# A change to a kernel

A Trainium2 kernel in raw Bass. Each change is traced through the code before it is run; then its result is given, and at the end why.

## The inputs

From the reference program:

~~~python
D_MODEL = 1024
BATCH = 1
SEQ = 1024
DEPTH = 1
N_MIXERS = 4
EPS = 1e-6
LN_EPS = 1e-5
CHUNK = 128
D_FF = 4 * D_MODEL
GM_WIDTH = 2 * D_MODEL
GM_GROUPS = 8
GM_GDIM = GM_WIDTH // GM_GROUPS
S5_WIDTH = D_MODEL
S5_GROUP = 16
S5_GROUPS = S5_WIDTH // S5_GROUP
S5_STATE = 64
S5_DT_MIN = 1e-3
S5_DT_MAX = 1e-1
RET_HEADS = max(4, D_MODEL // 256)
RET_DK = D_MODEL // RET_HEADS
RET_DV = 2 * RET_DK
RET_QD = RET_HEADS * RET_DK
RET_VD = RET_HEADS * RET_DV
ROPE_BASE = 10000.0
SC_WIDTH = D_MODEL
CONV_WIDTH = 3
kernel_name = "interleaved_hybrid_gmlp_s5_retnet_shortconv"
~~~

The reference program's inputs, by name, type and shape:

~~~text
x: float32 [1, 1024, 1024]
norm1_g: float32 [1, 1024]
norm2_g: float32 [1, 1024]
mlp_w1: float32 [1, 1024, 4096]
mlp_w2: float32 [1, 4096, 1024]
final_g: float32 [1024]
a_w_in: float32 [1, 1024, 4096]
a_ln_g: float32 [1, 2048]
a_ws: float32 [1, 8, 128, 128]
a_bs: float32 [1, 8, 128]
a_w_out: float32 [1, 2048, 1024]
b_w_in: float32 [0, 1024, 1024]
b_log_dt: float32 [0, 64]
b_a_re: float32 [0, 64, 64]
b_a_im: float32 [0, 64, 64]
b_b_re: float32 [0, 64, 64, 16]
b_b_im: float32 [0, 64, 64, 16]
b_c_re: float32 [0, 64, 16, 64]
b_c_im: float32 [0, 64, 16, 64]
b_d: float32 [0, 1024]
b_w_glu: float32 [0, 1024, 2048]
c_w_in: float32 [0, 1024, 6144]
c_gn_g: float32 [0, 2048]
c_w_out: float32 [0, 2048, 1024]
d_w_in: float32 [0, 1024, 3072]
d_conv_w: float32 [0, 3, 1, 1024]
d_w_out: float32 [0, 1024, 1024]
~~~

## The kernel

This version passes the check below. Parts that the changes do not touch are left out, as marked.

~~~python
from contextlib import ExitStack
import concourse.bass as bass
from concourse import mybir
F32 = mybir.dt.float32
F32R = mybir.dt.float32r
ALU = mybir.AluOpType
ACT = mybir.ActivationFunctionType
P = 128
T = 1024
D = 1024
W = 2 * D
F = 4 * D
GROUPS = 8
NB = 512
MT = T // P
KT = D // P
JT = W // P
BANKS = 8
QT = NB // P
WARM_UP = 4
EPS = 1e-6
LN_EPS = 1e-5
SINGLES = 8
DOUBLES = 3
SUMMED = [2, 3, 4, 5, 6, 7]
S_SINGLE = ["a11", "a12", "s2", "s1", "s3", "s4", "a22"]
S_DOUBLE = ["a11", "s1", "s2", "s4", "s3", "a12", "a22"]
COMBOS = ["a12", "s2", "s1", "s3", "s4", "a22"]
REGIONS = ["a11", "a12", "a22", "s2", "s3", "s4", "s1"]
OUT_ORDER = [0, 1, 2, 4, 3, 5, 6, 7]
READY = [(0, 1), (2, 4), (3, 5, 6), (7,)]
BLOCKS = ["c11", "c22", "c12", "c21"]
CHAIN_START = {0, 1, 3}
CHAIN_START_DOUBLE = {0, 1, 5}
def kind(n):
    return "v" if n < 2 else "u" if n < 4 else "hid"
def slot(n, pos):
    return 7 * n + pos + (7 if n >= 4 else 0)
def slot_double(d, pos):
    return 28 + pos if d == 0 else 63 + 7 * (d - 1) + pos
def unit(n, pos, k):
    return 4 * (7 * n + pos) + k + (56 if n >= 4 else 0)
def unit_double(d, pos, k):
    return (112 if d == 0 else 280 + 56 * (d - 1)) + 8 * pos + k
def done(u):
    return u + 2
def t_sum(n, i):
    return 4 * n + i + 1 + (8 if n >= 4 else 0)
def t_sum_double(d, i):
    return (16 if d == 0 else 40 + 8 * (d - 1)) + i + 1
def acted_count(n, blk, m):
    i = BLOCKS.index(blk)
    return (12 * n if n < 4 else 48 + 16 * (n - 4)) + 4 * i + m + 1
def relu_count(n, blk, m):
    return 12 * (n - 4) + 4 * BLOCKS.index(blk) + m + 1
def block_piece(n, blk, m):
    return 16 * n + 4 * BLOCKS.index(blk) + m + 1
def norm_count(n, blk, m):
    return 16 * (n - 2) + 4 * ["c11", "c12", "c22", "c21"].index(blk) + m + 1
def s_sum(n, i):
    return 4 * SUMMED.index(n) + i + 1
def stored(s, n):
    return 16 * (SUMMED.index(n) + (0 if s in ("s1", "s2") and n > 3 else 1))
def places(n):
    odd = n in (1, 3, 4, 6)
    return {"b11": 2 if odd else 0, "b21": 3 if odd else 1, "b12": 0 if odd else 2, "b22": 1 if odd else 3}
def trunk(nc, x, norm1_g, norm2_g, mlp_w1, mlp_w2, final_g, a_w_in, a_ln_g, a_ws, a_bs, a_w_out, out):
# ... lines 68 to 74 left out
    with ExitStack() as ctx:
        def at(name, shape, offset, dt=F32):
            return nc.alloc_sbuf_tensor_at(name, shape, dt, offset=offset)
        def sem(name):
            return ctx.enter_context(nc.semaphore(name))
        BASE = 4224
        REGION = 16384
        HALF = 8192
# ... lines 83 to 87 left out
        def region(name):
            return BASE + REGION * REGIONS.index(name)
# ... lines 90 to 103 left out
        def view(offset, blocks):
            first = (offset - BASE) // 2048
            return memory[:, first:first + blocks, :]
# ... lines 107 to 128 left out
        def tiny(name, shape):
            size = 4
            for s in shape[1:]:
                size *= s
            t = at(name, shape, tiny_at[0])
            tiny_at[0] += (size + 31) // 32 * 32
            return t
# ... lines 136 to 158 left out
        ps = ctx.enter_context(nc.psum_tensor("banks", [P, BANKS, NB], F32))
        sums_dram = nc.dram_tensor("sums", [len(SUMMED), 7, P, QT * NB], F32).ap()
        v_dram = nc.dram_tensor("v_blocks", [2, 4, P, QT * NB], F32).ap()
        y_dram = nc.dram_tensor("y_blocks", [4, P, QT * NB], F32).ap()
        def sums_of(n, s):
            return sums_dram[SUMMED.index(n), REGIONS.index(s)].rearrange("p (k s) -> p k s", s=NB)
        def v_of(n, blk):
            return v_dram[n, BLOCKS.index(blk)].rearrange("p (k s) -> p k s", s=NB)
        def y_of(blk):
            return y_dram[BLOCKS.index(blk)].rearrange("p (k s) -> p k s", s=NB)
# ... lines 169 to 176 left out
        def weight_double(d, h, b):
            kb, fb = int(b[1]) - 1, int(b[2]) - 1
            source, first = (w_out_v, 8 * h) if d == 0 else (w2_v, 16 * (d - 1) + 8 * h)
            return source[:, first + 4 * kb:first + 4 * kb + 4, NB * fb:NB * (fb + 1)]
        def summed_of(d, h):
            return (2, 4, 6)[d] + h
# ... lines 183 to 211 left out
        s_summed = sem("s_summed")
# ... lines 213 to 236 left out
        def set_of(s):
            return range(4 * (s % 2), 4 * (s % 2) + 4)
        def chain_set(n):
            return set_of(slot(n, 0))
        def other_set(n):
            return set_of(slot(n, 1))
        def left_buffer(d, half):
            turn = half + (14 if d == 2 else 0)
            return turn % 3
        def left_index(d, half):
            b = left_buffer(d, half)
            if b == 2:
                return (region("a22") - BASE) // 2048
            return (q_at - BASE) // 2048 + 4 * ((0 if d == 0 else 2) + b)
        def right_index(pos):
            place = {0: "s2", 1: "s2", 2: "s1", 3: "s4", 4: "s3", 5: "s2", 6: "s1"}[pos]
            return (region(place) - BASE) // 2048
        def left_first(d, pos, k):
            return left_buffer(d, 2 * pos + k // 4) == 2
        def pair_of(d, pos, k):
            i = left_index(d, 2 * pos + k // 4) + k % 4
            j = right_index(pos) + k
            i, j = min(i, j), max(i, j)
            return memory[:, i:j + 1:j - i, :]
        Y_FINAL = {"c12": 3, "c22": 4, "c11": 5, "c21": 6}
        def filled(eng, what, bank):
            eng.wait_ge(full[bank], fill[what, bank] + 1)
        def emptied(eng, what, bank):
            eng.wait_ge(drained[bank], fill[what, bank] + 1)
        def y_final(eng, blk):
            for bank in set_of(slot_double(0, Y_FINAL[blk])):
                emptied(eng, ("double", 0, Y_FINAL[blk]), bank)
        def combo_high_count(n, s):
            return (10 if n == 4 else 0) + 4 + COMBOS.index(s) + 1
        def combo_low_count(n, s):
            return (10 if n == 4 else 0) + 4 + COMBOS.index(s) + 1
        block = ctx.enter_context(nc.Block())
        @block.tensor
        def _(pe):
            def begin_fill(what, bank):
                fill[what, bank] = fills[bank]
                if fills[bank]:
                    pe.wait_ge(drained[bank], fills[bank])
                fills[bank] += 1
            def products(bank, stat_high, stat_low, mov_high, mov_low, start, stop, begins):
# ... lines 282 to 285 left out
                nc.tensor.matmul(ps[:, bank, :], stat_high, mov_low, start=False, stop=False, skip_group_check=True)
                last = nc.tensor.matmul(ps[:, bank, :], stat_low, mov_high, start=False, stop=stop,
                                        skip_group_check=True)
                if stop:
                    last.then_inc(full[bank], 1)
            def single_unit(n, pos, k):
                s = S_SINGLE[pos]
# ... lines 293 to 310 left out
                        products(bank, ring_high[e][:, c], ring_low[e][:, c], high[s][:, k, :], low[s][:, k, :],
                                 start, stop, m == 0)
            def double_unit(d, pos, k):
                pe.wait_ge(low_done, unit_double(d, pos, k) + 1)
                e = (k + 2) % 4
                left, right = (0, 1) if left_first(d, pos, k) else (1, 0)
                for m in range(4):
                    bank = set_of(slot_double(d, pos))[m]
                    if k == 0:
                        begin_fill(("double", d, pos), bank)
                    c = slice(m * P, (m + 1) * P)
                    products(bank, pair_high[e][:, left, c], pair_low[e][:, left, c],
                             pair_high[e][:, right, :], pair_low[e][:, right, :],
                             k == 0 and pos in CHAIN_START_DOUBLE, k == 7, m == 0)
            def last_units():
                for m in range(4):
                    bank = set_of(slot_double(2, 6))[m]
                    c = slice(m * P, (m + 1) * P)
                    for k in range(4, 8):
                        if m == 0:
                            pe.wait_ge(low_done, unit_double(2, 6, k) + 1)
                        e = (k + 2) % 4
                        left, right = (0, 1) if left_first(2, 6, k) else (1, 0)
                        products(bank, pair_high[e][:, left, c], pair_low[e][:, left, c],
                                 pair_high[e][:, right, :], pair_low[e][:, right, :], False, k == 7, m == 0)
            def mini(n, blk):
                held = rows[:, 4:8, 0:NB] if blk == "c12" else spare
                banks = chain_set(n) if blk == "c21" else other_set(n)
                fb = int(blk[2]) - 1
                pe.wait_ge(normed, norm_count(n, blk, 3))
                for m in range(4):
                    begin_fill(("mini", n, blk), banks[m])
                    g = 4 * (n - 2) + 2 * fb + m // 2
                    for c in range(4):
                        mm = nc.tensor.matmul(ps[:, banks[m], c * P:(c + 1) * P], held[:, c, m * P:(m + 1) * P],
                                              ws_t[:, g, :], start=True, stop=True)
                    mm.then_inc(full[banks[m]], 1)
            def warm(count):
                for _ in range(count):
                    nc.tensor.matmul(ps[:, 0, 0:P], ident[:, :], ident[:, :], start=True, stop=True)
            def first_turn():
                for k in range(4):
                    begin_fill(("turn", 0, "a11"), 4 + k)
                for c in range(4):
                    pe.wait_ge(x_scaled, c + 1)
                    for k in range(4):
                        tr = nc.tensor.transpose(ps[:, 4 + k, c * P:(c + 1) * P], rows[:, c, k * P:(k + 1) * P],
                                                 ident[:, :])
                        if c == 3:
                            tr.then_inc(full[4 + k], 1)
                    warm(3 if c < 3 else 5)
            def turn(n, blk, banks):
                tb, kb = int(blk[1]) - 1, int(blk[2]) - 1
                if n == 0:
                    pe.wait_ge(x_scaled if kb == 0 else x_scaled_b, 4 * tb + 4)
                else:
                    kb = 1 - kb
                    name = f"c{tb + 1}{kb + 1}"
                    y_final(pe, name)
                for k in range(4):
                    begin_fill(("turn", n, blk), banks[k])
                    f = (4 * kb + k) * P
                    for c in range(4):
                        tr = nc.tensor.transpose(ps[:, banks[k], c * P:(c + 1) * P],
                                                 rows[:, 4 * tb + c, f:f + P], ident[:, :])
                    tr.then_inc(full[banks[k]], 1)
            def single(n):
                for pos in range(7):
                    if pos == 3 and n == 1:
                        pe.wait_ge(ws_masked, 1)
                        for i in range(2):
                            bank = other_set(1)[2 + i]
                            begin_fill("ws", bank)
                            for c in range(4):
                                tr = nc.tensor.transpose(ps[:, bank, c * P:(c + 1) * P], ws_nat[:, 4 * i + c, :],
                                                         ident[:, :])
                            tr.then_inc(full[bank], 1)
                    for k in range(4):
                        single_unit(n, pos, k)
                        if n == 0 and pos == 0 and k > 0:
                            turn(0, {1: "a12", 2: "a21", 3: "a22"}[k], set_of(1))
                        if n == 4 and pos == 0 and k == 1:
                            turn(4, "a22", set_of(slot(4, 1)))
                        if pos == 4 and k == 1 and kind(n) == "u":
                            if n == 2:
                                for bank in other_set(1)[2:4]:
                                    emptied(pe, "ws", bank)
                            mini(n, "c11")
                        if pos == 0 and k == 2 and n == 3:
                            mini(2, "c21")
                        if pos == 6 and k == 1 and kind(n) == "u":
                            mini(n, "c22")
                if kind(n) == "u":
                    mini(n, "c12")
            def double(d):
                for pos in range(7):
                    if d == 0 and pos == 5:
                        turn(4, "a11", set_of(slot_double(0, 5)))
                    for k in range(4 if (d, pos) == (2, 6) else 8):
                        double_unit(d, pos, k)
                        if d == 0 and pos == 0 and k == 2:
                            mini(3, "c21")
                        if d == 0 and pos == 6 and k == 2:
                            turn(4, "a21", set_of(slot_double(0, 5)))
                        if d == 0 and pos == 6 and k == 5:
                            turn(4, "a12", set_of(slot_double(0, 5)))
            pe.wait_ge(ident_done, 1)
            warm(3 * WARM_UP)
            pe.wait_ge(gains_landed, 48)
            n_gains = 2 * KT + JT
            begin_fill("gains", 7)
            nc.tensor.transpose(ps[:, 7, 0:n_gains], gain_rows[:, :], ident[0:n_gains, 0:n_gains])\
              .then_inc(full[7], 1)
            warm(3)
            first_turn()
            for n in range(4):
                single(n)
            double(0)
            for n in range(4, 8):
                single(n)
            double(1)
            double(2)
            last_units()
        @block.sync
        def _(sp):
            counts = {}
            def load(key, dst, src, signal, name):
                counts[name] = counts.get(name, 0) + 16
                landed[key] = (signal, counts[name])
                sp.dma_start(dst, src).then_inc(signal, 16)
            def load_weight(n, b):
                i = places(n)["b11" if b == "b21 again" else b]
                load((b, n), quarter[i][:, :, :], weight(n, b[0:3]), quarter_landed[i], f"quarter{i}")
            pair_place = {"b11": pair_b11, "b12": pair_b12, "b22": pair_b22, "b21": pair_b11}
            pair_sem = {"b11": "b11", "b12": "b12", "b22": "b22", "b21": "b11"}
            def load_pair(d, b):
                for h in range(2):
                    load((b, d, h), pair_place[b][:, 4 * h:4 * h + 4, :], weight_double(d, h, b),
                         pair_landed[pair_sem[b], h], f"pair_{pair_sem[b]}_{h}")
            def load_left(d, half):
                pos, h = half // 2, half % 2
                n = summed_of(d, h)
                s = S_DOUBLE[pos]
                b = left_buffer(d, half)
                dst = left3 if b == 2 else quarter[(0 if d == 0 else 2) + b]
                signal = left3_landed if b == 2 else quarter_landed[(0 if d == 0 else 2) + b]
                name = "left3" if b == 2 else f"quarter{(0 if d == 0 else 2) + b}"
                sp.wait_ge(sum_stored[s], stored(s, n))
                load(("left", d, half), dst[:, :, :], sums_of(n, s), signal, name)
            def left_freed(d, half):
                if half >= 3:
                    old = half - 3
                    sp.wait_ge(low_done, unit_double(d, old // 2, 4 * (old % 2) + 3) + 1)
                elif d == 2:
                    old = half + 11
                    sp.wait_ge(low_done, unit_double(1, old // 2, 4 * (old % 2) + 3) + 1)
                elif half == 2:
                    n = 3 if d == 0 else 7
                    filled(sp, ("product", n, 6), set_of(slot(n, 6))[3])
                else:
                    n = 3 if d == 0 else 7
                    sp.wait_ge(low_done, unit(n, 4 + half, 3) + 1)
            def store_sum(n, s, src):
                sp.dma_start(sums_of(n, s), src).then_inc(sum_stored[s], 16)
            def block_ready(n, blk):
                if kind(n) == "u":
                    sp.wait_ge(gated, block_piece(n - 2, blk, 3))
                elif kind(n) == "v" and blk == "c21":
                    for bank in chain_set(n):
                        emptied(sp, ("product", n, 6), bank)
                else:
                    sp.wait_ge(acted, acted_count(n, blk, 3))
            def store_block(n, blk):
                block_ready(n, blk)
                if kind(n) == "v":
                    sp.dma_start(v_of(n, blk), block_of[blk]).then_inc(v_stored[blk], 16)
                else:
                    store_sum(n, {"c11": "a11", "c22": "a22", "c12": "a12"}[blk], block_of[blk])
            def store_s(n, i):
                s, src = [("s3", spare[:, :, :]), ("s1", block_of["c21"]), ("s2", block_of["c22"]),
                          ("s4", block_of["c12"])][i]
                sp.wait_ge(s_summed, s_sum(n, i))
                store_sum(n, s, src)
            def load_v(n, blk):
                held = n - 2
                sp.wait_ge(v_stored[blk], 16 * (held + 1))
                if blk == "c12":
                    load(("v", n, blk), block_of["c21"], v_of(held, blk), v12_landed, "v12")
                else:
                    load(("v", n, blk), spare[:, :, :], v_of(held, blk), spare_landed, "spare")
            def previous_rest(n):
                if n >= 0 and kind(n) == "u":
                    store_block(n, "c22")
                    store_block(n, "c12")
                if n >= 0 and kind(n) == "v":
                    store_block(n, "c21")
            def single(n):
                prev = n - 1 if n != 4 else -1
                previous_rest(prev)
                if prev in SUMMED:
                    store_s(prev, 0)
                if prev in SUMMED:
                    store_s(prev, 1)
                    store_s(prev, 2)
                if kind(n) == "u":
                    if prev in SUMMED:
                        sp.wait_ge(sum_stored["s3"], 16 * (SUMMED.index(prev) + 1))
                    load_v(n, "c11")
                if prev in SUMMED:
                    store_s(prev, 3)
                if kind(n) == "u":
                    if prev in SUMMED:
                        sp.wait_ge(sum_stored["s1"], stored("s1", prev))
                    else:
                        sp.wait_ge(v_stored["c21"], 16 * (prev + 1))
                        sp.wait_ge(ln_counted, block_piece(prev, "c21", 3))
                    load_v(n, "c12")
                sp.wait_ge(low_done, unit(n, 3, 3) + 1)
                load_weight(n, "b21 again")
                if n in (3, 7):
                    filled(sp, ("product", n, 2), set_of(slot(n, 2))[3])
                    load_pair(0 if n == 3 else 1, "b11")
                if kind(n) == "v" or kind(n) == "hid":
                    store_block(n, "c11")
                if kind(n) == "u":
                    for bank in other_set(n):
                        filled(sp, ("mini", n, "c11"), bank)
                    load_v(n, "c22")
                    store_block(n, "c11")
                if n not in (3, 7):
                    sp.wait_ge(low_done, unit(n, 4, 3) + 1)
                    load_weight(n + 1, "b11")
                    sp.wait_ge(t_summed, t_sum(n, 3))
                    load_weight(n + 1, "b12")
                    sp.wait_ge(low_done, unit(n, 5, 3) + 1)
                    load_weight(n + 1, "b21")
                else:
                    d = 0 if n == 3 else 1
                    left_freed(d, 0)
                    load_left(d, 0)
                    filled(sp, ("product", n, 4), set_of(slot(n, 4))[3])
                    load_pair(d, "b12")
                    left_freed(d, 1)
                    load_left(d, 1)
                if kind(n) != "u":
                    store_block(n, "c22")
                if n not in (3, 7):
                    sp.wait_ge(low_done, unit(n, 6, 3) + 1)
                    load_weight(n + 1, "b22")
                else:
                    filled(sp, ("product", n, 5), set_of(slot(n, 5))[3])
                    load_pair(d, "b22")
                if kind(n) != "u":
                    store_block(n, "c12")
                if kind(n) == "u":
                    for bank in other_set(n):
                        filled(sp, ("mini", n, "c22"), bank)
                    load_v(n, "c21")
            def load_rows(d, blk):
                load(("rows", d, blk), block_of[blk],
                     {"c11": x_v[:, 0:4, 0:NB], "c12": x_v[:, 0:4, NB:], "c21": x_v[:, 4:8, 0:NB],
                      "c22": x_v[:, 4:8, NB:]}[blk] if d == 0 else y_of(blk), rows_landed[blk], f"rows_{blk}")
            def double(d):
                def left(half):
                    left_freed(d, half)
                    load_left(d, half)
                if d < 2:
                    n = 3 if d == 0 else 7
                    last = 16 * (SUMMED.index(n) + 1)
                    previous_rest(n)
                    left(2)
                    store_s(n, 0)
                    sp.wait_ge(sum_stored["a11"], last)
                    if d == 1:
                        sp.wait_ge(y_stored["c11"], 16)
                    load_rows(d, "c11")
                    if d == 1:
                        store_s(n, 1)
                        left(3)
                    left(4)
                    if d == 1:
                        left(5)
                        store_s(n, 2)
                        store_s(n, 3)
                        left(6)
                    for blk, s in (("c22", "s2"), ("c21", "s1"), ("c12", "s4")):
                        if d == 0 and blk == "c12":
                            store_s(n, 3)
                        if d == 0 and blk != "c12":
                            sp.wait_ge(s_summed, s_sum(n, 2))
                        else:
                            sp.wait_ge(sum_stored[s], stored(s, n))
                        if d == 1:
                            sp.wait_ge(y_stored[blk], 16)
                        load_rows(d, blk)
                else:
                    left(2)
                    left(3)
                    left(4)
                    left(5)
                if d == 0:
                    for bank in chain_set(3):
                        filled(sp, ("mini", 3, "c21"), bank)
                    sp.dma_start(final_b[:, :], final_g.rearrange("(a d) -> a d", a=1).to_broadcast([P, D]))\
                      .then_inc(final_landed, 16)
                sp.wait_ge(low_done, unit_double(d, 1, 7) + 1)
                sp.wait_ge(t_summed, t_sum_double(d, 3))
                load_pair(d, "b21")
                if d != 1:
                    left(6)
                if d == 0:
                    sp.wait_ge(t_summed, t_sum(3, 3))
                    load_weight(4, "b11")
                    sp.wait_ge(low_done, unit(3, 6, 3) + 1)
                    load_weight(4, "b21")
                for half in (7, 8):
                    left(half)
                if d == 1:
                    sp.wait_ge(low_done, unit_double(1, 3, 7) + 1)
                    sp.wait_ge(t_summed, t_sum_double(1, 5))
                    load_pair(2, "b22")
                for half in (9, 10):
                    left(half)
                if d == 1:
                    sp.wait_ge(low_done, unit_double(1, 4, 7) + 1)
                    load_pair(2, "b12")
                if d == 0:
                    y_final(sp, "c12")
                    sp.dma_start(y_of("c12"), block_of["c12"]).then_inc(y_stored["c12"], 16)
                for half in (11, 12):
                    left(half)
                if d == 1:
                    sp.wait_ge(low_done, unit_double(1, 5, 7) + 1)
                    load_pair(2, "b11")
                    left_freed(2, 0)
                    load_left(2, 0)
                left(13)
                if d == 1:
                    left_freed(2, 1)
                    load_left(2, 1)
                if d == 0:
                    y_final(sp, "c22")
                    sp.dma_start(y_of("c22"), block_of["c22"]).then_inc(y_stored["c22"], 16)
                    y_final(sp, "c11")
                    sp.dma_start(y_of("c11"), block_of["c11"]).then_inc(y_stored["c11"], 16)
                    sp.wait_ge(low_done, unit_double(0, 6, 3) + 1)
                    load_weight(4, "b12")
                    sp.wait_ge(low_done, unit_double(0, 6, 7) + 1)
                    load_weight(4, "b22")
                    y_final(sp, "c21")
                    sp.dma_start(y_of("c21"), block_of["c21"]).then_inc(y_stored["c21"], 16)
            for m in range(4):
                sp.dma_start(rows[:, m], x_v[:, m]).then_inc(x_landed[m], 16)
            sp.dma_start(quarter[0][:, 0:1, :], weight(0, "b11")[:, 0:1, :]).then_inc(first_landed, 16)
            load(("b11", 0), quarter[0][:, 1:4, :], weight(0, "b11")[:, 1:4, :], quarter_landed[0], "quarter0")
            for m in range(4, MT):
                sp.dma_start(rows[:, m], x_v[:, m]).then_inc(x_landed[m], 16)
            load_weight(0, "b21")
            load_weight(0, "b12")
            load_weight(0, "b22")
            sp.dma_start(ws_nat[:, :, :], ws_v).then_inc(ws_landed, 16)
            sp.dma_start(bias[:, :, :].rearrange("p g t -> p (g t)"),
                         a_bs.rearrange("a g t -> a (g t)").to_broadcast([P, GROUPS * P])).then_inc(bias_landed, 16)
            for n in range(4):
                single(n)
            double(0)
            for n in range(4, 8):
                single(n)
            double(1)
            double(2)
            for i, m in enumerate(OUT_ORDER):
                sp.wait_ge(o_done, i + 1)
                sp.wait_ge(o_done_b, i + 1)
                sp.dma_start(out_v[:, m], rows[:, m]).then_inc(out_stored, 16)
            sp.wait_ge(out_stored, 16 * MT)
        @block.scalar
        def _(act):
            act.dma_start(gain_rows[0:KT, :], norm1_g.rearrange("a (k p) -> (a k) p", p=P)).then_inc(gains_landed, 16)
            act.dma_start(gain_rows[KT:2 * KT, :], norm2_g.rearrange("a (k p) -> (a k) p", p=P))\
               .then_inc(gains_landed, 16)
            act.dma_start(gain_rows[2 * KT:, :], a_ln_g.rearrange("a (k p) -> (a k) p", p=P)).then_inc(gains_landed, 16)
            def right_ready(n, pos):
                if pos in (0, 1, 5):
                    act.wait_ge(*landed[["b11", "b21", "", "", "", "b22"][pos], n])
                else:
                    act.wait_ge(t_summed, t_sum(n, {2: 1, 3: 0, 4: 2, 6: 3}[pos]))
            def right_place(n, pos):
                return quarter[places(n)[{0: "b11", 1: "b21", 2: "b21", 3: "b11", 4: "b12", 5: "b22", 6: "b21"}[pos]]]
            def split_high(n, pos, k):
# ... lines 700 to 717 left out
            def split_pair_high(d, pos, k):
# ... lines 719 to 723 left out
                else:
                    act.wait_ge(*landed["left", d, 2 * pos + h])
                if pos in (0, 3, 5):
                    act.wait_ge(*landed[["b11", "", "", "b22", "", "b21"][pos], d, h])
                else:
                    act.wait_ge(t_summed, t_sum_double(d, {1: 0, 2: 2, 4: 4, 6: 6}[pos] + h))
                j = 8 * pos + k
                last = 3 if d == 0 else 7
                if d < 2 and j < 2:
                    filled(act, ("product", last, 1), set_of(slot(last, 1))[3])
                elif d < 2 and j == 2:
                    act.wait_ge(unit_begun, done(u - 5))
                elif d < 2 and j == 3:
                    filled(act, ("product", last, 6), set_of(slot(last, 6))[3])
                elif k != 3:
                    act.wait_ge(unit_begun, done(u - 4))
# ... lines 740 to 744 left out
            def next_high(n, k):
                if n in (3, 7):
                    split_pair_high(0 if n == 3 else 1, 0, k)
                else:
                    split_high(n, 7, k)
# ... lines 750 to 760 left out
            def first_high(k):
                filled(act, ("turn", 0, "a11"), 4 + k)
                nc.scalar.activation(high["a11"][:, k, :], ps[:, 4 + k, :], ACT.Copy, scale=g1[:, k:k + 1])\
                  .then_inc(combo_high, 1)
            def high_a11(n, banks):
                for k in range(4):
                    emptied(act, ("turn", n, "a11"), banks[k])
                    nc.scalar.activation(high["a11"][:, k, :], raw_a11[:, k, :], ACT.Copy).then_inc(combo_high, 1)
# ... lines 769 to 962 left out
            def square_x(m):
                act.wait_ge(x_landed[m], 16)
                nc.scalar.activation((junk_a if m < 4 else junk_b)[:, m % 4, :], rows[:, m, :], ACT.Square,
                                     accum_out=x_sq[:, m:m + 1]).then_inc(x_squared, 1)
            def root_x(m):
                act.wait_ge(x_squared, m + 1)
                nc.scalar.activation(x_rms[:, m:m + 1], x_sq[:, m:m + 1], ACT.Sqrt, bias=eps[:, :], scale=1.0 / D)\
                  .then_inc(x_rooted, 1)
# ... lines 971 to 993 left out
            def finish_b(m):
                act.wait_ge(o_multiplied, m + 1)
                act.wait_ge(o_step, 3 if m < 4 else m)
                nc.scalar.activation(rows[:, m, NB:], rows[:, m, NB:], ACT.Copy, scale=o_rstd[:, m:m + 1])\
                  .then_inc(o_done_b, 1)
# ... lines 999 to 1008 left out
        def _(dve):
            def scale_x(m):
                c = slice(m, m + 1)
                dve.wait_ge(x_rooted, m + 1)
                nc.vector.reciprocal(x_rstd[:, c], x_rms[:, c]).then_inc(x_inverted, 1)
                dve.wait_ge(x_inverted, m + 1)
                nc.vector.tensor_scalar(rows[:, m, 0:NB], rows[:, m, 0:NB], x_rstd[:, c], None, ALU.mult)\
                  .then_inc(x_scaled, 1)
            def right_place(n, pos):
                return quarter[places(n)[{0: "b11", 1: "b21", 2: "b21", 3: "b11", 4: "b12", 5: "b22", 6: "b21"}[pos]]]
            def split_low(n, pos, k):
                if pos == 7:
                    n, pos = n + 1, 0
                dve.wait_ge(high_done, unit(n, pos, k) + 1)
                nc.vector.tensor_tensor(ring_low[k][:, :], right_place(n, pos)[:, k, :],
                                        ring_high[k][:, :].bitcast(F32), ALU.subtract).then_inc(low_done, 1)
            def split_pair_low(d, pos, k):
                if pos == 7:
                    d, pos = d + 1, 0
                e = (k + 2) % 4
                dve.wait_ge(high_done, unit_double(d, pos, k) + 1)
                nc.vector.tensor_tensor(pair_low[e][:, :, :], pair_of(d, pos, k), pair_high[e][:, :, :].bitcast(F32),
                                        ALU.subtract).then_inc(low_done, 1)
            def next_low(n, k):
                if n in (3, 7):
                    split_pair_low(0 if n == 3 else 1, 0, k)
                else:
                    split_low(n, 7, k)
# ... lines 1037 to 1055 left out
            def sum_t_double(d, i, h):
                c = slice(4 * h, 4 * h + 4)
                if i == 0:
                    dve.wait_ge(*landed["b11", d, h])
                    dve.wait_ge(*landed["b12", d, h])
                    dve.wait_ge(low_done, unit_double(d, 0, 4 * h + 3) + 1)
                    args = pair_b11[:, c], pair_b12[:, c], pair_b11[:, c]
                elif i == 1:
                    dve.wait_ge(*landed["b22", d, h])
                    dve.wait_ge(t_summed, t_sum_double(d, h))
                    args = pair_t2[:, c], pair_b22[:, c], pair_b11[:, c]
                elif i == 2:
                    dve.wait_ge(t_summed, t_sum_double(d, h))
                    args = pair_b12[:, c], pair_b22[:, c], pair_b12[:, c]
                else:
                    dve.wait_ge(*landed["b21", d, h])
                    dve.wait_ge(low_done, unit_double(d, 2, 4 * h + 3) + 1)
                    args = pair_t2[:, c], pair_b11[:, c], pair_t2[:, c]
                nc.vector.tensor_tensor(*args, ALU.subtract).then_inc(t_summed, 1)
            def first_low(k):
                dve.wait_ge(combo_high, k + 1)
                nc.vector.scalar_tensor_tensor(out=low["a11"][:, k, :], in0=ps[:, 4 + k, :], scalar=g1[:, k:k + 1],
                                               in1=high["a11"][:, k, :].bitcast(F32), op0=ALU.mult, op1=ALU.subtract)\
                  .then_inc(combo_low, 1)
            def evict_turned(blk, k):
                dst, f = (raw_a11, k) if blk == "a11" else (raw_a12, 4 + k)
                filled(dve, ("turn", 0, blk), 4 + k)
                if blk == "a11":
                    dve.wait_ge(combo_low, k + 1)
                nc.vector.tensor_scalar(dst[:, k, :], ps[:, 4 + k, :], g1[:, f:f + 1], None, ALU.mult)\
                  .then_inc(drained[4 + k], 1)
            def low_a11(n, k):
                dve.wait_ge(combo_high, (10 if n == 4 else 0) + k + 1)
                nc.vector.tensor_tensor(low["a11"][:, k, :], raw_a11[:, k, :], high["a11"][:, k, :].bitcast(F32),
                                        ALU.subtract).then_inc(combo_low, 1)
            def low_combo(n, s):
                dve.wait_ge(combo_high, combo_high_count(n, s))
                nc.vector.tensor_tensor(low[s][:, :, :], raw_of[s][:, :, :], high[s][:, :, :].bitcast(F32),
                                        ALU.subtract).then_inc(combo_low, 1)
# ... lines 1095 to 1126 left out
            ADD_TO = ["c11", "c22", "c12", "c12", "c22", "c11", "c21"]
            def add_rows(d, pos, steps=range(4)):
                blk = ADD_TO[pos]
                tb = int(blk[1]) - 1
                before = {3: (d, 2), 4: (d, 1), 5: (d, 0)}.get(pos)
                if before is None and d < 2:
                    dve.wait_ge(*landed["rows", d, blk])
                elif before is None:
                    before = d - 1, Y_FINAL[blk]
                for m in steps:
                    bank = set_of(slot_double(d, pos))[m]
                    filled(dve, ("double", d, pos), bank)
                    if before:
                        emptied(dve, ("double", *before), set_of(slot_double(*before))[m])
                    piece = block_of[blk][:, m, :]
                    if d == 0:
                        nc.vector.tensor_tensor(piece, ps[:, bank, :], piece, ALU.add).then_inc(drained[bank], 1)
                    else:
                        nc.vector.scalar_tensor_tensor(
                            out=piece, in0=ps[:, bank, :], scalar=y_r2[:, 4 * tb + m:4 * tb + m + 1], in1=piece,
                            op0=ALU.mult, op1=ALU.add).then_inc(drained[bank], 1)
# ... lines 1148 to 1180 left out
            def gate(n, blk):
                gate_sum(n, blk, 0)
                gate_sum(n, blk, 1)
                gate_product(n, blk, 0)
                gate_sum(n, blk, 2)
                gate_product(n, blk, 1)
                gate_sum(n, blk, 3)
                gate_product(n, blk, 2)
                gate_product(n, blk, 3)
            def sum_s(n, i):
                last = SUMMED.index(n)
                c = block_of
                if i == 0:
                    if kind(n) == "u":
                        dve.wait_ge(gated, block_piece(n - 2, "c21", 3))
                    else:
                        dve.wait_ge(acted, acted_count(n, "c21", 3))
                    if last:
                        dve.wait_ge(sum_stored["s3"], 16 * last)
                    args = spare[:, :, :], c["c11"], c["c21"], ALU.subtract
                elif i == 1 and n == 3:
                    dve.wait_ge(low_done, unit_double(0, 0, 3) + 1)
                    args = quarter[0][:, :, :], c["c21"], c["c22"], ALU.add
                elif i == 1:
                    args = c["c21"], c["c21"], c["c22"], ALU.add
                elif i == 2 and n == 3:
                    dve.wait_ge(low_done, unit_double(0, 1, 3) + 1)
                    dve.wait_ge(s_summed, s_sum(n, 0))
                    args = left3[:, :, :], c["c22"], spare[:, :, :], ALU.subtract
                elif i == 2:
                    dve.wait_ge(sum_stored["a22"], 16 * (last + 1))
                    dve.wait_ge(s_summed, s_sum(n, 0))
                    args = c["c22"], c["c22"], spare[:, :, :], ALU.subtract
                else:
                    dve.wait_ge(sum_stored["a12"], 16 * (last + 1))
                    dve.wait_ge(s_summed, s_sum(n, 2))
                    s2 = left3[:, :, :] if n == 3 else c["c22"]
                    args = c["c12"], c["c12"], s2, ALU.subtract
                nc.vector.tensor_tensor(*args).then_inc(s_summed, 1)
            def single(n):
# ... lines 1221 to 1246 left out
                    split_low(n, 1, 2)
                    split_low(n, 1, 3)
                sum_t(n, 1)
                split_low(n, 2, 0)
                if n in (0, 4):
                    low_combo(n, "s2")
                if summed:
                    sum_s(prev, 0)
                split_low(n, 2, 1)
                if n in (0, 4):
                    sum_combo(n, "s1")
                if summed:
                    sum_s(prev, 1)
                split_low(n, 2, 2)
                if summed:
                    sum_s(prev, 2)
                split_low(n, 2, 3)
                if n in (1, 2):
                    count_v(prev, "c21")
                if n == 2:
                    dve.wait_ge(ln_counted, 32)
                    for m in range(MT):
                        nc.vector.bn_aggr(ln_mv[:, m, :], ln_stats[:, m, :, :].rearrange("p a b -> p (a b)"))\
                          .then_inc(ln_step, 1)
                    dve.wait_ge(ln_step, MT)
                    nc.vector.tensor_scalar(ln_ve[:, :], ln_mv[:, :, 1], LN_EPS, None, ALU.add).then_inc(ln_step, 1)
                    dve.wait_ge(ln_rooted, 1)
                    nc.vector.reciprocal(ln_rstd[:, :], ln_std[:, :]).then_inc(ln_step, 1)
                    dve.wait_ge(ln_step, MT + 2)
                    nc.vector.scalar_tensor_tensor(out=ln_shift[:, :], in0=ln_mv[:, :, 0], scalar=-1.0,
                                                   in1=ln_rstd[:, :], op0=ALU.mult, op1=ALU.mult).then_inc(ln_step, 1)
                add_block(n, "c11")
                split_low(n, 3, 0)
                if n in (0, 4):
                    low_combo(n, "s1")
                split_low(n, 3, 1)
                if summed:
                    sum_s(prev, 3)
                split_low(n, 3, 2)
                sum_t(n, 2)
                split_low(n, 3, 3)
                if n == 1:
                    for i in range(2):
                        bank = other_set(1)[2 + i]
                        filled(dve, "ws", bank)
                        nc.vector.tensor_copy(ws_t[:, 4 * i:4 * i + 4, :],
                                              ps[:, bank, :].rearrange("p (g s) -> p g s", s=P))\
                          .then_inc(drained[bank], 1)
                if n == 2:
                    dve.wait_ge(bias_landed, 16)
                split_low(n, 4, 0)
                split_low(n, 4, 1)
                if n in (0, 4):
                    low_combo(n, "s3")
                    sum_combo(n, "s4")
                if n < 2:
                    count_v(n, "c11")
                split_low(n, 4, 2)
                split_low(n, 4, 3)
                split_low(n, 5, 0)
                split_low(n, 5, 1)
                if n in (0, 4):
                    low_combo(n, "s4")
                if kind(n) == "u":
                    gate(n, "c11")
                sum_t(n, 3)
                split_low(n, 5, 2)
                if kind(n) == "u":
                    for kept in (2, 3):
                        for bank in set_of(slot(n, kept)):
                            emptied(dve, ("product", n, kept), bank)
                    nc.vector.tensor_tensor(block_of["c12"], block_of["c12"], block_of["c22"], ALU.add)\
                      .then_inc(p5_added, 1)
                split_low(n, 5, 3)
                add_block(n, "c22")
                split_low(n, 6, 0)
                if n in (0, 4):
                    low_combo(n, "a22")
                split_low(n, 6, 1)
                split_low(n, 6, 2)
                split_low(n, 6, 3)
                add_block(n, "c12")
                next_low(n, 0)
                if n < 2:
                    count_v(n, "c22")
                next_low(n, 1)
                if kind(n) == "u":
                    gate(n, "c22")
                next_low(n, 2)
                if kind(n) == "u":
                    gate(n, "c12")
                next_low(n, 3)
                if n < 2:
                    count_v(n, "c12")
            def double(d):
                last = {0: 3, 1: 7}.get(d)
                if d == 0:
                    sum_t_double(d, 0, 0)
                    split_pair_low(d, 0, 4)
                    split_pair_low(d, 0, 5)
                    gate(3, "c21")
                    split_pair_low(d, 0, 6)
                    split_pair_low(d, 0, 7)
                    sum_t_double(d, 0, 1)
                    split_pair_low(d, 1, 0)
                    sum_s(3, 0)
                    sum_s(3, 1)
                    split_pair_low(d, 1, 1)
                    split_pair_low(d, 1, 2)
                    split_pair_low(d, 1, 3)
                elif d == 1:
                    sum_t_double(d, 0, 0)
                    split_pair_low(d, 0, 4)
                    sum_s(7, 0)
                    split_pair_low(d, 0, 5)
                    sum_s(7, 1)
                    split_pair_low(d, 0, 6)
                    split_pair_low(d, 0, 7)
                    sum_t_double(d, 0, 1)
                    for k in range(4):
                        split_pair_low(d, 1, k)
                else:
                    add_rows(1, 6)
                    sum_t_double(d, 0, 0)
                    for k in range(4, 8):
                        split_pair_low(d, 0, k)
                    sum_t_double(d, 0, 1)
                    for k in range(4):
                        split_pair_low(d, 1, k)
                for pos in range(1, 7):
                    if d == 1 and pos == 1:
                        dve.wait_ge(y_squared, 16)
                        nc.vector.tensor_scalar(y_ms_a[:, :], y_sq[:, 1, :], 1.0 / D, EPS, ALU.mult, ALU.add)\
                          .then_inc(y_step, 1)
                        dve.wait_ge(y_step, 1)
                        nc.vector.scalar_tensor_tensor(out=y_ms[:, :], in0=y_sq[:, 0, :], scalar=1.0 / D,
                                                       in1=y_ms_a[:, :], op0=ALU.mult, op1=ALU.add).then_inc(y_step, 1)
                        dve.wait_ge(y_step, 2)
                        nc.vector.reciprocal(y_r2[:, :], y_ms[:, :]).then_inc(y_step, 1)
                        dve.wait_ge(y_step, 3)
                    add_rows(d, pos - 1)
                    for k in range(4, 8):
                        split_pair_low(d, pos, k)
                        if k < 6 and pos in (1, 2, 4):
                            sum_t_double(d, {1: 1, 2: 2, 4: 3}[pos], k - 4)
                        if pos == 1 and (d, k) in ((0, 4), (1, 6)):
                            sum_s(last, 2)
                        if pos == 1 and d < 2 and k == 7:
                            sum_s(last, 3)
                        if d == 0 and pos == 5:
                            low_a11(4, k - 4)
                        if d == 2 and pos == 6 and k == 5:
                            dve.wait_ge(o_squared, 8)
                            nc.vector.tensor_scalar(o_ms_a[:, :], o_sq[:, 1, :], 1.0 / D, EPS, ALU.mult, ALU.add)\
                              .then_inc(o_step, 1)
                            dve.wait_ge(final_landed, 16)
                    if pos == 6 and d == 0:
                        sum_combo(4, "s3")
                    for k in range(4):
                        if pos < 6 or d == 1:
                            split_pair_low(d, pos + 1, k)
                        elif d == 0:
                            split_low(3, 7, k)
            def finish_first():
                dve.wait_ge(o_squared, 12)
                dve.wait_ge(o_step, 1)
                nc.vector.scalar_tensor_tensor(out=o_ms[:, :], in0=o_sq[:, 0, 0:4], scalar=1.0 / D,
                                               in1=o_ms_a[:, 0:4], op0=ALU.mult, op1=ALU.add).then_inc(o_step, 1)
                add_rows(2, 6, [0])
                dve.wait_ge(o_rooted, 1)
                nc.vector.reciprocal(o_rstd[:, 0:4], o_rms[:, 0:4]).then_inc(o_step, 1)
                dve.wait_ge(o_step, 3)
            def finish_a(m):
                nc.vector.scalar_tensor_tensor(out=rows[:, m, 0:NB], in0=rows[:, m, 0:NB], scalar=o_rstd[:, m:m + 1],
                                               in1=final_b[:, 0:NB], op0=ALU.mult, op1=ALU.mult).then_inc(o_done, 1)
            scale_x(0)
            filled(dve, "gains", 7)
            nc.vector.tensor_copy(gains[:, :], ps[:, 7, 0:2 * KT + JT]).then_inc(drained[7], 1)
            for m in range(1, 4):
                scale_x(m)
            emptied(dve, "gains", 7)
            split_low(0, 0, 0)
            first_low(0)
            first_low(1)
            evict_turned("a11", 0)
            split_low(0, 0, 1)
            first_low(2)
            evict_turned("a11", 1)
            evict_turned("a11", 2)
            first_low(3)
            evict_turned("a11", 3)
            split_low(0, 0, 2)
            scale_x(4)
            scale_x(5)
            evict_turned("a12", 0)
            evict_turned("a12", 1)
            scale_x(6)
            scale_x(7)
            split_low(0, 0, 3)
            for n in range(4):
                single(n)
            double(0)
            for n in range(4, 8):
                single(n)
            double(1)
            double(2)
            finish_first()
            for i, m in enumerate((4, 5, 6, 7)):
                for ready in READY[i][0:2] if i < 3 else ():
                    finish_a(ready)
                dve.wait_ge(o_rooted, m - 2)
                nc.vector.reciprocal(o_rstd[:, m:m + 1], o_rms[:, m:m + 1]).then_inc(o_step, 1)
                if i < 3:
                    add_rows(2, 6, [i + 1])
                dve.wait_ge(o_step, m)
                if i > 1:
                    finish_a(m)
        @block.gpsimd
        def _(pool):
            def scale_x_b(m):
                pool.wait_ge(x_inverted, m + 1)
                nc.gpsimd.tensor_scalar(rows[:, m, NB:], rows[:, m, NB:], x_rstd[:, m:m + 1], None, ALU.mult)\
                  .then_inc(x_scaled_b, 1)
            nc.gpsimd.memset(ident[:, :], 0.0).then_inc(ident_zero, 1)
            pool.wait_ge(ident_zero, 1)
            nc.gpsimd.affine_select(out=ident[:, :], in_=ident[:, :], compare_op=ALU.not_equal, fill=1.0,
                                    base=0, pattern=[[-1, P]], channel_multiplier=1).then_inc(ident_done, 1)
            nc.gpsimd.memset(eps[:, :], EPS).then_inc(eps_set, 1)
            for m in range(MT):
                scale_x_b(m)
            pool.wait_ge(ws_landed, 16)
            nc.gpsimd.affine_select(out=ws_nat[:, :, :], in_=ws_nat[:, :, :], compare_op=ALU.is_ge, fill=0.0, base=0,
                                    pattern=[[0, GROUPS], [-1, P]], channel_multiplier=1).then_inc(ws_masked, 1)
            pool.wait_ge(final_landed, 16)
            for m in range(MT):
                pool.wait_ge(o_squared, m + 1)
                nc.gpsimd.tensor_tensor(rows[:, m, NB:], rows[:, m, NB:], final_b[:, NB:], ALU.mult)\
                  .then_inc(o_multiplied, 1)
_INS = ["x", "norm1_g", "norm2_g", "mlp_w1", "mlp_w2", "final_g", "a_w_in", "a_ln_g", "a_ws", "a_bs", "a_w_out"]
def kernel(**inputs):
    import numpy as _np
    import concourse.bacc as _bacc
    from concourse import mybir as _mybir
    from concourse.bass_utils import run_bass_kernel_spmd as _run
    nc = _bacc.Bacc("TRN2", target_bir_lowering=False, num_devices=1, dynamic_dma_scratch_size=4096)
    arrays, args = {}, []
    for name in _INS:
        a = _np.ascontiguousarray(inputs[name])
        arrays[f"in_{name}_dram"] = a
        args.append(nc.dram_tensor(f"in_{name}_dram", a.shape, _mybir.dt.from_np(a.dtype), kind="ExternalInput").ap())
    args.append(nc.dram_tensor("out_0_dram", (1, T, D), F32, kind="ExternalOutput").ap())
# ... lines 1498 to 1501 left out
~~~

## The check

Each version is built for the chip and then run in the instruction-level simulator with its race detector on. The run must end, and the outputs must be finite and agree with the reference within bounds. A version can fail by a data race, a semaphore race, a deadlock, NaN or inf, wrong values, a read of memory that it has not written, or a refusal by the build. The simulator fills memory that was never written with NaN and refuses most reads of bytes that still belong to an earlier tile.

## Change 1, to the kernel above

~~~diff
--- before.py
+++ after.py
@@ -408,7 +408,7 @@
                         turn(4, "a11", set_of(slot_double(0, 5)))
                     for k in range(4 if (d, pos) == (2, 6) else 8):
                         double_unit(d, pos, k)
-                        if d == 0 and pos == 0 and k == 2:
+                        if d == 0 and pos == 0 and k == 3:
                             mini(3, "c21")
                         if d == 0 and pos == 6 and k == 2:
                             turn(4, "a21", set_of(slot_double(0, 5)))
@@ -589,13 +589,13 @@
                         left(3)
                     left(4)
                     if d == 1:
+                        store_s(n, 2)
                         left(5)
-                        store_s(n, 2)
-                        store_s(n, 3)
-                        left(6)
                     for blk, s in (("c22", "s2"), ("c21", "s1"), ("c12", "s4")):
-                        if d == 0 and blk == "c12":
+                        if blk == "c12":
                             store_s(n, 3)
+                        if d == 1 and blk == "c12":
+                            left(6)
                         if d == 0 and blk != "c12":
                             sp.wait_ge(s_summed, s_sum(n, 2))
                         else:
@@ -1344,8 +1344,8 @@
                     sum_t_double(d, 0, 0)
                     split_pair_low(d, 0, 4)
                     split_pair_low(d, 0, 5)
+                    split_pair_low(d, 0, 6)
                     gate(3, "c21")
-                    split_pair_low(d, 0, 6)
                     split_pair_low(d, 0, 7)
                     sum_t_double(d, 0, 1)
                     split_pair_low(d, 1, 0)
@@ -1363,8 +1363,11 @@
                     split_pair_low(d, 0, 6)
                     split_pair_low(d, 0, 7)
                     sum_t_double(d, 0, 1)
-                    for k in range(4):
-                        split_pair_low(d, 1, k)
+                    split_pair_low(d, 1, 0)
+                    split_pair_low(d, 1, 1)
+                    sum_s(7, 2)
+                    split_pair_low(d, 1, 2)
+                    split_pair_low(d, 1, 3)
                 else:
                     add_rows(1, 6)
                     sum_t_double(d, 0, 0)
@@ -1389,9 +1392,9 @@
                         split_pair_low(d, pos, k)
                         if k < 6 and pos in (1, 2, 4):
                             sum_t_double(d, {1: 1, 2: 2, 4: 3}[pos], k - 4)
-                        if pos == 1 and (d, k) in ((0, 4), (1, 6)):
-                            sum_s(last, 2)
-                        if pos == 1 and d < 2 and k == 7:
+                        if pos == 1 and (d, k) == (0, 4):
+                            sum_s(3, 2)
+                        if pos == 1 and (d, k) in ((0, 7), (1, 5)):
                             sum_s(last, 3)
                         if d == 0 and pos == 5:
                             low_a11(4, k - 4)
~~~

### Trace

1. The diff, hunk by hunk.
 - Hunk 1 (PE): `mini(3, "c21")` moves from after unit k=2 to after unit k=3 of `double(0)`, pos 0. It touches banks of `chain_set(3)`, `spare`, `normed`, `full`.
 - Hunk 2 (SP, `double`): for d=1 the order becomes `store_s(7,1)`, `left(3)`, `left(4)`, `store_s(7,2)`, `left(5)`, then the rows loop. `store_s(7,3)` and `left(6)` move inside the loop, before the c12 load. It touches c22, c21, c12, `s_summed`, `sum_stored`, and the left buffers.
 - Hunk 3 (DVE): `split_pair_low(0,0,6)` moves before `gate(3,"c21")`.
 - Hunk 4 (DVE): `sum_s(7,2)` is placed between splits (1,1,1) and (1,1,2).
 - Hunk 5 (DVE): in pos 1, d=0 keeps `sum_s(3,2)` at k=4 and `sum_s(3,3)` at k=7. For d=1, `sum_s(7,3)` moves from k=7 to k=5.

2. Hunk 1, banks. `slot(3,0)` = 21 is odd, so the mini fills banks 4 to 7. `slot_double(0,0)` = 28 is even, so the pos 0 chain holds banks 0 to 3. `slot_double(0,1)` = 29 uses 4 to 7, and its `begin_fill` still follows the mini. Unit k=3 begins no fill, so every `fill[what, bank]` number stays the same. No bank conflict arises.

3. Hunk 1, waits. Unit (0,0,3) is number 115 and needs `low_done` 116. `next_low(3, 3)` supplies that before DVE enters `double(0)`. The mini waits for `normed` = 16 + 12 + 3 + 1 = 32, and `load_v(3, "c21")` feeding it is issued at the end of SP's `single(3)`. Nothing needed by unit 115 depends on the mini, so the move adds no cycle here.

4. Hunk 3. Could split 6 before the gate deadlock? `split_pair_low(0,0,6)` waits for `high_done` 119. The ACT split of u=118 has `elif k != 3: act.wait_ge(unit_begun, done(u - 4))`, which is done(114) = 116. By the meaning of `done`, that is unit 115 begun. Unit 115 now stands ahead of the mini on PE, so split 6 does not need the mini, and the gate after it can then wait for the mini. Split 7 needs 117, unit 116 begun, which lies after the mini; it stays after the gate. The `begins` increment and the ACT order are partly left out, and neither is altered. The old PE order put unit 115 behind the mini, so whatever produces `normed` 32 could not have depended on split 6. The printed lines close this.

5. Hunk 3, reuse of `pair_low[(6+2)%4]` = entry 0. Its last reader is unit 114, finished once unit 115 has begun, and split 6 is behind that through `high_done`. Closed.

6. Hunk 5 for d=0. `(0, 4)` gives `sum_s(3, 2)` with `last` = 3, and `(0, 7)` gives `sum_s(3, 3)`. Both match the former positions. In SP, the d=0 loop still runs `store_s(3, 3)` just before the c12 load. Unchanged.

7. Hunk 4: is `sum_s(7,2)` safe early? SUMMED index of 7 is 5. It waits for `sum_stored["a22"]` 96, issued in `single(7)`'s `store_block(n, "c22")`, and for `s_summed` 21, so `spare` is written. It writes c22 in place after `sum_s(7,1)` has read c22 earlier on the same DVE queue; `sum_t_double(1, 0, 1)` between them waits for `low_done` 288, which split 7 raises after that read. Splits 6, 7, `sum_t_double` and two further splits lie between them. It brings `s_summed` to 23. Closed.

8. Deadlock through SP for d=1. `left(3)` needs `low_done` 284, `left(4)` 288, `left(5)` = unit_double(1,1,3)+1 = 292, `left(6)` = 296. `store_s(7,2)` needs 23, which DVE gives before splits (1,1,2) and (1,1,3), so SP can proceed to 292. Splits (1,1,4..7) use half 3, already loaded. `store_s(7,3)` needs 24, given by DVE at k=5 of pos 1; DVE reaches it after `add_rows(1, 0)`, which needs rows c11, loaded earlier. `add_rows(1,1)` needs rows c22, loaded before the c12 turn. No cycle appears.

9. Hunk 2: who still reads c22 when rows c22 is loaded? For n=7, `sum_s(7,3)` takes `s2 = left3[:, :, :] if n == 3 else c["c22"]`, so it computes c12 − c22 and reads block c22. The new SP order is `store_s(7,2)` (waits `s_summed` 23), `left(5)` (waits `low_done` 292), then the loop's first trip. There d=1 takes `sp.wait_ge(sum_stored[s], stored(s, n))`, with s = "s2": 16·(5+0) = 80. Then `y_stored["c22"]` 16, then `load_rows(1, "c22")`, a DMA that overwrites `block_of["c22"]`.

10. Does any of those waits imply `s_summed` 24? The s2 store itself depends only on 23. `low_done` 292 is split (1,1,3), which DVE issues before the pos 1 loop. `y_stored["c22"]` was raised in `double(0)`. `sum_s(7,3)` comes later on DVE: after the y steps, `add_rows(1,0)`, splits (1,1,4) and (1,1,5), and two `sum_t_double` calls. Its own waits are `sum_stored["a12"]` 96 and `s_summed` 23, neither concerning the rows load. Before the change, `store_s(n, 3)` stood ahead of the loop and its wait for 24 ordered the read before the load. That wait now comes only at the third trip, two loads too late.

11. Could the c21 load have the same trouble? c21 is read by `sum_s(7,0)`, by `sum_s(7,1)` itself and by the s1 store; the wait for `sum_stored["s1"]` 80 covers all three. The c12 load follows `store_s(7,3)` and `sum_stored["s4"]` 96. Both are closed; only c22 is open.

12. What would be met first? The DVE read of c22 in `sum_s(7,3)` and the DMA write of rows c22 have no path between them in either direction on any schedule. The load can land first; s4 of n=7 would then be wrong in the left operand of `double(2)`. Wrong values would only show at the end of the run, whereas the unordered pair is caught by the race detector at the access. The forecast is a data race on block c22 between `load_rows(1, "c22")` and `sum_s(7, 3)`.

Verdict before the run: it fails with a data race (chance of passing: 3 in 100).

### Result

The version failed with a data race.

~~~text
RaceCondition: Single-core race (core 0)
WRITE(rows_74) without proper synchronization with prior op READ(rows_74) which is DVE instruction #655, but this WRITE is only synchronized with DVE instructions through #643. The current op is SDMA packets on HWDGE queue of SP (qSPDynamicHW) engines 0,1,2,3,4,5,6,7,8,9,10,11,12,13,14,15 (#148 on engine 0).
Prior Instruction I-10240 : DVE TensorTensor wait:S[s_summed]>=23 out=[dt.float32@rows_74_set+512:[[8192, 128], [1024, 4], [1, 512]]] in=[dt.float32@rows_74_set+512:[[8192, 128], [1024, 4], [1, 512]], dt.float32@rows_74_set+4608:[[8192, 128], [1024, 4], [1, 512]]] op=AluOpType.subtract  update:S[s_summed]++1
Current Instruction I-6275 :  SP DMACopy wait:S[y_stored_c22]>=16 out=[dt.float32@rows_74_set+4608:[[8192, 128], [1024, 4], [1, 512]]] in=[dt.float32@y_blocks_set+262144:[[512, 512], [1, 1], [1, 512]]] queue=qSPDynamicHW mode=Copy oob_is_err=True cce_op=AluOpType.bypass single_packet=False ant_dge_precooked=False  update:S[rows_landed_c22]+=16
~~~

## Trying a fix

Steps 9 and 10 hold. The message's WRITE, I-6275, is `load_rows(1, "c22")`; the prior READ, I-10240 (DVE #655, waits for 23), is `sum_s(7, 3)`. SP is synchronized only through #643. The load needs a wait for `s_summed` 24; adding only that keeps the deferred s4 store and `left(6)`.

~~~diff
--- before.py
+++ after.py
@@ -595,4 +595,6 @@
                         if blk == "c12":
                             store_s(n, 3)
+                        if d == 1 and blk == "c22":
+                            sp.wait_ge(s_summed, s_sum(n, 3))
                         if d == 1 and blk == "c12":
                             left(6)
~~~

The wait for 24 puts the last read of c22 before the load. DVE reaches that sum with rows c11 and left half 3 already issued, and needs rows c22 only in `add_rows(1, 1)`, so no cycle arises. SP already waited for 24 before these loads in the passing kernel. No count changes. The remaining risk is a second fault hidden behind the first, in the moved `left(6)` or in a left-out ACT line. Chance of passing: 92 in 100.

The patched version passed the check.

The run confirms that a wait for 24 before the c22 load removes the reported race, and that the check finds no second fault behind it; the patched version was not run on a chip. It is a cure: 24 is raised by the read itself. It gives up the c22 load's early issue, and holds the c21 load queued behind it.

## Why change 1 failed

A load over a block must be ordered after every earlier compute read of the block on another engine, by a wait for a count that the reader raises or for one that is reached only after the read; the completed s2 store accounts for its own read of c22 and not for the later difference `c12 - c22`. The code and the message give this rule. In the original kernel `store_s(n, 3)` stood ahead of the c22 load. A chip would be exposed too: the Trainium skill's architecture page calls unsynchronised concurrent access to the same memory a real hazard.

The trace in hindsight. Steps 9 and 10 decided it: they named the load, the read and each wait that falls short of `s_summed` 24. Step 4 rested partly on lines left out, the `unit_begun` increment and parts of `split_pair_high`, so its "The printed lines close this" claims too much. The patched version keeps the PE move, the gate order and the early `sum_s(7, 2)`, and passes, which supports steps 2 to 5 and 7 for the check, though no run tested those hunks alone. The wrong s4 of step 12 was not observed.

To carry over. When a store is moved later on a DMA queue, list every later load that relied on the wait inside it, including loads over operands that the stored result was computed from. Here the s4 store's wait for `s_summed` 24 also guarded c22, which the s2 store's completion does not.
